# A change to a kernel

A Trainium2 kernel in Tile. Each change is traced through the code before it is run; then its result is given, and at the end why.

## The inputs

From the reference program:

~~~python
D_MODEL = 1024
BATCH = 1
SEQ = 2048
DEPTH = 1
GRID_W = 64
NA_HEADS = 8
NA_HEAD_DIM = 64
D_ATTN = NA_HEADS * NA_HEAD_DIM
NA_KH = 8
NA_KW = 16
Q_BLOCK_W = 16
K_BLOCK_W = 2 * NA_KW
N_COL_BLOCKS = GRID_W // Q_BLOCK_W
CONV_CH = 512
CONV_K = 31
D_FF = 2816
FFN_CONV_K = 3
D_IN = 3 * D_ATTN + 2 * CONV_CH + 2 * D_MODEL
EPS = 1e-6
NEG = -1e30
kernel_name = "hybrid_natten_conformer_convffn_block"
_drawn_inputs = setup_inputs
def setup_inputs(seed: int = 0) -> dict:
    key = jax.random.key(seed)
    ks = jax.random.split(key, 20)
    n = jax.random.normal
    f32 = jnp.float32
    L = DEPTH
    return {
        "x": n(ks[0], (BATCH, SEQ, D_MODEL), f32),
        "norm1_g": 1.0 + 0.05 * n(ks[1], (L, D_MODEL), f32),
        "w_in": n(ks[2], (L, D_MODEL, D_IN), f32) * D_MODEL ** -0.5,
        "b_in": 0.01 * n(ks[3], (L, D_IN), f32),
        "rpb": 0.1 * n(ks[4], (L, NA_HEADS, 2 * NA_KH - 1, 2 * NA_KW - 1), f32),
        "w_na_out": n(ks[5], (L, D_ATTN, D_MODEL), f32) * D_ATTN ** -0.5,
        "conv_dw_w": n(ks[6], (L, CONV_K, CONV_CH), f32) * CONV_K ** -0.5,
        "conv_dw_b": 0.01 * n(ks[7], (L, CONV_CH), f32),
        "conv_ln_g": 1.0 + 0.05 * n(ks[8], (L, CONV_CH), f32),
        "conv_ln_b": 0.01 * n(ks[9], (L, CONV_CH), f32),
        "w_conv_out": n(ks[10], (L, CONV_CH, D_MODEL), f32) * CONV_CH ** -0.5,
        "w_out": n(ks[11], (L, D_MODEL, D_MODEL), f32) * D_MODEL ** -0.5,
        "norm2_g": 1.0 + 0.05 * n(ks[12], (L, D_MODEL), f32),
        "w_up": n(ks[13], (L, D_MODEL, 2 * D_FF), f32) * D_MODEL ** -0.5,
        "ffn_dw_w": n(ks[14], (L, FFN_CONV_K, 2 * D_FF), f32) * FFN_CONV_K ** -0.5,
        "ffn_dw_b": 0.01 * n(ks[15], (L, 2 * D_FF), f32),
        "w_down": n(ks[16], (L, D_FF, D_MODEL), f32) * D_FF ** -0.5,
        "norm_f_g": 1.0 + 0.05 * n(ks[17], (D_MODEL,), f32),
    }
def setup_inputs(seed=0):
    import zlib
    import numpy as np
    out = dict(_drawn_inputs(seed))
    spreads = {}
    factors = {'b_in': 8.0,
     'rpb': 7.15,
     'conv_dw_b': 8.0,
     'conv_ln_g': 2.821,
     'conv_ln_b': 8.0,
     'ffn_dw_b': 7.514}
    for name, (base, spread) in spreads.items():
        noise = np.random.default_rng([zlib.crc32(name.encode()), seed]).standard_normal(out[name].shape)
        drawn = base * np.exp(spread * noise) if base else spread * noise
        out[name] = __import__('jax').numpy.asarray(drawn.astype(out[name].dtype))
    for name, factor in factors.items():
        out[name] = (out[name] * factor).astype(out[name].dtype)
    return out
~~~

## The kernel

This version passes the check below. Parts that the changes do not touch are left out, as marked.

~~~python
import itertools
from contextlib import ExitStack
import numpy as np
import concourse.bacc as _bacc
import concourse.bass as bass
import concourse.tile as tile
from concourse import mybir
from concourse.bass_utils import run_bass_kernel_spmd as _run
from concourse.masks import make_identity
F32 = mybir.dt.float32
F32R = mybir.dt.float32r
BF16 = mybir.dt.bfloat16
# ... lines 13 to 15 left out
PSUM = bass.MemoryType.PSUM
DRAM = bass.MemoryType.DRAM
S = 2048
D = 1024
KC = D // 128
HALF = 1024
# ... lines 22 to 24 left out
FF = 2816
NF = FF // 128
EPS = 1e-6
NEG = -1e30
BIG = 3.0e38
COL_START = (0, 8, 24, 32)
# ... lines 31 to 33 left out
BANKS = (
    ((0, ((0, 0),)), (1, ((0, 1), (1, 0)))),
    ((2, ((0, 2), (1, 1))), (3, ((1, 2), (2, 0)))),
    ((4, ((1, 3), (2, 1))), (5, ((2, 2), (3, 0)))),
    ((6, ((2, 3), (3, 1))), (7, ((3, 2),))),
)
C_BIN, C_G1, C_G2, C_DWB, C_LNG, C_LNB, C_FFB = 0, 36, 44, 52, 56, 60, 64
# ... lines 41 to 53 stand in the diff
        for q in range(16):
            cs = min(max(16 * n + q - 8, 0), 48)
            for c in range(32):
                if cs <= COL_START[n] + c < cs + 16:
                    m[:, q, PATTERN[n], c] = 0.0
    return m.reshape(128, 96)
class Block:
    def __init__(self, tc, ctx, a):
        self.tc, self.nc, self.ctx, self.a = tc, tc.nc, ctx, a
    def T(self, shape, dtype=F32, name="t"):
        tag = self.tags.get(name, "e")
        return self.tp.tile(shape, dtype, name=name, tag=tag, bufs=self.bufs[tag])
    def split(self, hi, lo, src):
        self.nc.scalar.activation(hi, src, AF.Copy)
        self.nc.vector.tensor_tensor(lo, src, hi.bitcast(F32), op=ALU.subtract)
    def split_weights(self, raw):
        wh = self.wp.tile([128, 8, 128], F32R, name="wh", tag="wh")
        wl = self.wp.tile([128, 8, 128], F32R, name="wl", tag="wl")
        self.split(wh, wl, raw)
        return wh, wl
    def raw(self, *shape):
        return self.wp.tile(list(shape) or [128, 8, 128], F32, name="wraw", tag="wraw", bufs=NRAW)
    def col(self, base, i):
        return self.cols[:, base + i : base + i + 1]
    def rsqrt(self, y, v, t):
        nc = self.nc
        nc.vector.tensor_scalar(y.bitcast(I32), v.bitcast(I32), 1, None, ALU.arith_shift_right)
        nc.vector.tensor_scalar(y.bitcast(I32), y.bitcast(I32), -1.0, float(0x5F3759DF), ALU.mult, ALU.add)
        nc.vector.tensor_scalar(v, v, -0.5, None, ALU.mult)
        for _ in range(3):
            if y.shape[-1] == 1:
                nc.vector.scalar_tensor_tensor(t, y, y, v, ALU.mult, ALU.mult)
            else:
                nc.vector.tensor_tensor(t, y, y, op=ALU.mult)
                nc.vector.tensor_tensor(t, t, v, op=ALU.mult)
            nc.vector.scalar_tensor_tensor(y, t, 1.5, y, ALU.add, ALU.mult)
    def rstd(self, ms, n):
        v, r, t = [self.sp.tile([128, 1], F32, name=x, tag=x) for x in ("v", "r", "rt")]
# ... lines 92 to 99 stand in the diff
    def constants(self):
        nc, a = self.nc, self.a
        cp = self.cp
        self.ident = cp.tile([128, 128], F32, name="ident")
        make_identity(nc, self.ident)
# ... lines 105 to 108 left out
        self.ones = cp.tile([128, 128], F32R, name="ones")
        one = self.T([128, 128], name="one")
# ... lines 111 to 117 left out
            ps = self.pp.tile([128, 512], F32, name="pt", tag="pt")
# ... lines 119 to 138 left out
    def bias_tables(self):
        nc, a = self.nc, self.a
        self.bd = self.dp.tile([HEADS, 3, 128, 1280], F32, name="bd")
        pad = self.dp.tile([8, 15, 64], F32, name="rpad")
# ... lines 143 to 148 stand in the diff
        nc.sync.dma_start(pad.rearrange("h r c -> (h r) c"), z)
        for q in range(16):
# ... lines 151 to 163 stand in the diff
            )
            nc.vector.tensor_copy(e[:, 7:15], f[:, 3:11])
            nc.sync.dma_start(full[:, n], f)
            nc.sync.dma_start(ext[:, n], e)
            yield
# ... lines 169 to 175 left out
        for n in (2, 1, 0):
            for qr in range(8):
# ... lines 178 to 182 left out
                    put(n, qr, 256, 4, ev, 0)
                if qr <= 4:
                    put(n, qr, 896, 12, ev, 7 - qr)
                else:
# ... lines 187 to 197 stand in the diff
            g = self.col(gcol, kc)
            nc.scalar.activation(hi, ps[:, :n], AF.Copy, scale=g)
            nc.vector.scalar_tensor_tensor(lo, ps[:, :n], g, hi.bitcast(F32), ALU.mult, ALU.subtract)
            yield
    def x_tiles(self, t0, n, tile):
        xs = [tile() for _ in range(n)]
        for i, x in enumerate(xs):
# ... lines 205 to 211 stand in the diff
        yield from self.transposed(xs, C_G1, lambda kc: [X[kc][:, o + c : o + c + w] for o in (0, 512)])
    def matmuls(self, w, X):
        wh, wl = w
        ps = self.pp.tile([128, 512], F32, name="mm", tag="mm")
        mm = self.nc.tensor.matmul
        for kc in range(KC):
            mm(ps, wh[:, kc], X[kc][:, 0:512], start=kc == 0, stop=False)
            yield
# ... lines 220 to 222 left out
            yield
        return ps
    def w_in(self, chunk):
        raw = self.raw()
        w = self.a["w_in"][0].rearrange("(k p) c -> p k c", p=128)
        self.nc.sync.dma_start(raw, w[:, :, chunk * 128 : chunk * 128 + 128])
        return self.split_weights(raw)
    def piece(self, chunk, w, X, t0):
# ... lines 231 to 237 stand in the diff
            for b in range(2):
                yield from self.piece(i, w, X[b], half * HALF + b * 512)
    def pair(self, i, j, X, half):
        ws = [(i, self.w_in(i)), (j, self.w_in(j))]
        for b in range(2):
            gens = [self.piece(c, w, X[b], half * HALF + b * 512) for c, w in ws]
            for _ in range(KC):
# ... lines 245 to 251 left out
    def end_q(self, chunk, ps, t0):
# ... lines 253 to 260 left out
        hi = self.T([128, 4, 128], F32R, name="qh")
        lo = self.T([128, 4, 128], F32R, name="ql")
# ... lines 263 to 267 left out
    def end_k(self, chunk, ps, t0):
        nc = self.nc
        b = self.col(C_BIN, chunk)
        hi = self.T([128, 512], F32R, name="kh")
        lo = self.T([128, 512], F32R, name="kl")
        nc.scalar.activation(hi, ps, AF.Identity, bias=b)
# ... lines 274 to 277 left out
    def end_v(self, chunk, ps, t0):
        nc = self.nc
        v = self.T([128, 512], name="vT")
        nc.scalar.activation(v, ps, AF.Identity, bias=self.col(C_BIN, chunk))
        def rest():
            pt = self.pp.tile([128, 512], F32, name="pt", tag="s")
# ... lines 284 to 286 left out
            for j in range(2):
                o = self.T([128, 2, 2, 2, 64], F32R, name="vs")
                x = pv[:, 2 * j : 2 * j + 2]
                nc.scalar.activation(o[:, :, :, 0, :], x, AF.Copy)
                nc.vector.tensor_tensor(o[:, :, :, 1, :], x, o[:, :, :, 0, :].bitcast(F32), op=ALU.subtract)
                t = t0 + j * 256
                c = (chunk - 8) * 256
                nc.sync.dma_start(
# ... lines 295 to 300 stand in the diff
        t = self.T([128, 512], name="sig")
        nc.scalar.activation(t, ps, AF.Tanh, scale=0.5, bias=self.bhalf[:, chunk : chunk + 1])
        nc.vector.tensor_scalar(t, t, 0.5, 0.5, ALU.mult, ALU.add)
        self.sig[t0] = t
    def end_a(self, chunk, ps, t0):
        nc = self.nc
        t = self.sig.pop(t0)
        nc.vector.scalar_tensor_tensor(t, ps, self.col(C_BIN, chunk), t, ALU.add, ALU.mult)
# ... lines 309 to 313 left out
        nc.scalar.activation(t, ps, AF.Tanh, scale=0.5, bias=self.bhalf[:, chunk : chunk + 1])
        i = chunk - 20
        nc.sync.dma_start(self.gs[i // 8, (i % 8) * 128 : (i % 8) * 128 + 128, t0 : t0 + 512], t)
    def conv(self, t0, n):
        nc = self.nc
        lo, hi = max(t0 - 15, 0), min(t0 + n + 15, S)
        off = lo - (t0 - 15)
        for i in range(4):
# ... lines 322 to 328 left out
            acc = self.cvp.tile([128, n], F32, name="acc", tag="acc")
            w = lambda k: self.dw[:, k * 4 + i : k * 4 + i + 1]
            nc.vector.tensor_scalar(acc, u[:, 0:n], w(0), self.col(C_DWB, i), ALU.mult, ALU.add)
            for k in range(1, TAPS):
                nc.vector.scalar_tensor_tensor(acc, u[:, k : k + n], w(k), acc, ALU.mult, ALU.add)
                if k % 2 == 0:
                    yield
            nc.sync.dma_start(self.ys[rows, t0 : t0 + n], acc)
            yield
    def channel_mean(self, hi, lo):
        ps = self.pp.tile([128, 512], F32, name="pt", tag="pt")
# ... lines 340 to 414 stand in the diff
        if n == 0:
            if h % 2 == 0:
                state["att"] = P.tile([128, S], F32, name="att", tag="att", bufs=1)
            ks = state["ks"] = P.tile([128, S], F32R, name="ks", tag="ks")
# ... lines 419 to 430 left out
        return dict(state, h=h, n=n, probs=[])
    def att_scores(self, u):
        nc, P = self.nc, self.atp
        kv = u["ks"].rearrange("p (r c) -> p r c", c=64)
        q, bias, st = u["q"], u["bias"], COL_START[u["n"]]
        for rt in range(4):
# ... lines 437 to 439 left out
            for s in range(2):
                nc.tensor.matmul(
                    ps[:, :w],
                    q[:, s * 512 + rt * 128 : s * 512 + rt * 128 + 128],
                    kv[:, r0 : r0 + nr, st : st + 32],
                    start=s == 0,
                    stop=s == 1,
                )
            b0, bw = BIAS_COLS[rt]
# ... lines 449 to 499 stand in the diff
        nc.vector.tensor_tensor(
            att[mine].rearrange("p (r c) -> p r c", c=64)[:, :, n * 16 : n * 16 + 16],
            ot[mine].rearrange("p (r c) -> p r c", c=16),
# ... lines 503 to 509 stand in the diff
                hi = self.T([128, 512], F32R, name="ah")
                lo = self.T([128, 512], F32R, name="al")
                self.split(hi, lo, att[:, qd * 512 : qd * 512 + 512])
                for s, x in ((0, hi), (1, lo)):
                    nc.sync.dma_start(self.at[ch, qd, s, :], x.bitcast(F32))
    def flush(self):
# ... lines 516 to 534 stand in the diff
            return [[pool.tile([128, w], F32R, name="act", tag="act") for _ in range(KC)] for _ in range(2)]
        def drain(*gens):
            for g in gens:
                for _ in g:
# ... lines 539 to 545 stand in the diff
                X0 = acts(xp, 1024)
                first = self.pair(16, 12, X0, 0)
                h0 = self.hT(X0[0], 0, xs[0])
                for _ in range(3):
                    next(h0)
                next(first)
                xs.append(self.x_tiles(512, 4, tile))
                self.mix(itertools.islice(first, 95), (chain(h0, self.hT(X0[1], 0, xs[1])), 6 * MM_US))
                for _ in first:
                    pass
# ... lines 556 to 597 stand in the diff
                    t = self.ap.tile([128, 1028], F32R, name="act", tag="act")
                    nc.sync.dma_start(
# ... lines 600 to 622 stand in the diff
                nc.scalar.activation(m[:, 0:512], t[:, 0], AF.Copy, scale=0.5)
                nc.vector.scalar_tensor_tensor(
# ... lines 625 to 694 stand in the diff
            for kc in kcs:
                for x, y in ((0, 0), (0, 1), (1, 0)):
                    for b in range(3):
                        mm(
                            ps[:, b, 0:344],
                            w[x][:, kc],
                            H[kc][y][:, 342 * b : 342 * b + 344],
# ... lines 702 to 724 stand in the diff
                    c = self.fp.tile([128, 3, 342], F32, name=f"c{e}", tag=f"c{e}", bufs=2 - e)
                    tap = lambda k: self.fw[:, k * 2 * NF + ch : k * 2 * NF + ch + 1]
                    nc.scalar.activation(c, ps[:, :, 1:343], AF.Identity, scale=tap(1), bias=self.col(C_FFB, ch))
                    nc.vector.scalar_tensor_tensor(c, ps[:, :, 0:342], tap(0), c, ALU.mult, ALU.add)
                    nc.vector.scalar_tensor_tensor(c, ps[:, :, 2:344], tap(2), c, ALU.mult, ALU.add)
                    conv.append(c.rearrange("p b t -> p (b t)")[:, 0:HALF])
# ... lines 731 to 738 left out
        def down_group(j, G):
            W = []
            for e in range(2):
                wh = self.fp.tile([128, D], F32R, name="wdh", tag="wdh", bufs=3)
                wl = self.fp.tile([128, D], F32R, name="wdl", tag="wdl", bufs=3)
                raw = self.raw(128, D)
# ... lines 745 to 747 left out
            for tt in range(8):
                tok = slice(tt * 128, tt * 128 + 128)
                for nh in range(2):
                    c = slice(nh * 512, nh * 512 + 512)
                    ps = self.fps.tile([128, 512], F32, name="dn", tag="dn")
                    for e in range(2):
                        (gh, gl), (wh, wl) = G[e], W[e]
                        mm(ps, gh[:, tok], wh[:, c], start=e == 0, stop=False)
                        mm(ps, gh[:, tok], wl[:, c], start=False, stop=False)
                        mm(ps, gl[:, tok], wh[:, c], start=False, stop=e == 1)
                    nc.vector.tensor_tensor(acc[tt][:, c], ps, acc[tt][:, c], op=ALU.add)
# ... lines 759 to 771 stand in the diff
            k["reuse_waits"] = "tile"
        return self.tc.tile_pool(name=name, bufs=bufs, **k)
    def run(self):
        tc, nc, ctx = self.tc, self.nc, self.ctx
        pool = lambda c, *args, **k: c.enter_context(self.pool(*args, **k))
        self.dp = pool(ctx, "dram", 1, space=DRAM)
        dt = lambda name, shape: self.dp.tile(shape, F32, name=name)
        self.hs = dt("hs", [8, 2, 128, 1024])
        self.qs = dt("qs", [512, 4, 2, 512])
        self.ks = dt("ks", [512, 2, S])
        self.vs = dt("vs", [S, 1024])
        self.us = dt("us", [CC, S])
        self.gs = dt("gs", [2, D, S])
        self.ys = dt("ys", [CC, S])
        self.cs = dt("cs", [CC, 4, 2, 512])
        self.at = dt("at", [512, 4, 2, 512])
# ... lines 788 to 798 stand in the diff
        with ExitStack() as c:
            self.pp = _Psum(pool(c, "psb", 1, space=PSUM), {"mm": 2, "s": 2, "pt": 2})
            self.tp, self.tags, self.bufs = pool(c, "tb", 1), TAGS_B, BUFS_B
            self.wop = pool(c, "wo", 1)
            self.phase_b()
        with ExitStack() as c:
            self.fp = pool(c, "f", 1)
            self.fps = pool(c, "fps", 2, space=PSUM)
            self.gf = self.fp.tile([128, D], F32, name="gf")
# ... lines 808 to 822 stand in the diff
]
def kernel(**inputs):
    nc = _bacc.Bacc("TRN2", target_bir_lowering=False, num_devices=1)
# ... lines 826 to 837 left out
~~~

## The check

Each version is built for the chip and then run in the instruction-level simulator with its race detector on. The run must end, and the outputs must be finite and agree with the reference within bounds. A version can fail by a data race, a semaphore race, a deadlock, NaN or inf, wrong values, a read of memory that it has not written, or a refusal by the build. The simulator fills memory that was never written with NaN and refuses most reads of bytes that still belong to an earlier tile. Tile gives a tile its slot at its first write; tiles of one tag take their slots in the order in which the code first writes them, while other ready work may be reordered; a deadlock over slots is found when the kernel is built. The race detector takes semaphore waits and drains, with what follows from them, as order. Queue order serves between TensorE's matmuls and transposes, except in the row-tile case below; on another engine it does not order a compute instruction's write after an earlier compute instruction's read, whatever the distance. It also counts as data races, when nothing orders them, two engines on one PSUM bank and 32-partition quadrant, reads included; two matmuls from different row tiles of one tiling mode into one bank and quadrant; and two Pool instructions in which different Q7 cores both read or both write the same 16 partitions, the cores being counted from each operand's start partition. A wait on an engine's compute instruction covers its earlier compute instructions. Most reads of SBUF or PSUM bytes last written under another tensor's name are refused, padding included.

## Change 1, to the kernel above

~~~diff
--- before.py
+++ after.py
@@ -41,13 +41,13 @@
 NACT = 16
 NRAW = 3
 MM_US = 0.216
-CV_A, ATT_P, LN_A = 3.4, 0.54, 2
+CV_A, CV_T, ATT_P, LN_A, LN_P = 3.4, 8.0, 0.52, 4, 9.0
+E_A, AV_LAG, LN_B = 10, 2, 4.5
 _LN = ("y", "sq", "lt", "ch", "cl", "yh", "yl", "sh", "sl")
-TAGS_A = {n: "x" for n in (*_LN, "x", "re", "rt", "colsrc", "one")}
-BUFS_A = {"x": 5, "e": 6}
-TAGS_B = {"gt": "gt", "x": "x", "y": "y", "sq": "y", "lt": "y", "lv": "lv", "lr": "lr"}
-TAGS_B |= {n: "st" for n in ("h2", "ch", "cl", "yh", "yl", "sh", "sl")}
-BUFS_B = {"gt": 2, "x": 3, "y": 2, "lv": 1, "lr": 1, "st": 3}
+TAGS_A = {}
+BUFS_A = {"e": E_A}
+TAGS_B = {"gt": "gt", "x": "x", "lv": "lv", "lr": "lr", "h2": "h2"} | {n: "l" for n in _LN}
+BUFS_B = {"gt": 2, "x": 4, "l": 7, "lv": 1, "lr": 1, "h2": 4}
 def column_mask():
     m = np.full((HEADS, 16, 3, 32), NEG, np.float32)
     for n in (0, 1, 3):
@@ -92,8 +92,7 @@
         self.nc.vector.tensor_scalar(v, ms, 1.0 / n, EPS, ALU.mult, ALU.add)
         self.rsqrt(r, v, t)
         return r
-    def sumsq(self, x):
-        junk = self.sp.tile([128, D], BF16, name="junk", tag="junk", bufs=1)
+    def sumsq(self, x, junk):
         ms = self.sp.tile([128, 1], F32, name="ms", tag="ms")
         self.nc.scalar.activation(junk, x, AF.Square, accum_out=ms)
         return ms
@@ -143,6 +142,15 @@
         rtd = self.dp.tile([3, 16, 120, 32], F32, name="rtd")
         full = self.dp.tile([128, 3, 15, 32], F32, name="rfull")
         ext = self.dp.tile([128, 3, 23, 32], F32, name="rext")
+        pad3 = self.T([128, 48], name="zero")
+        nc.vector.memset(pad3, 0.0)
+        for c, w in ((0, 1), (S + 1, 3)):
+            for s in range(2):
+                nc.sync.dma_start(
+                    self.h2[s, :, :, c : c + w].rearrange("k p t -> p k t"),
+                    pad3[:, s * 24 : s * 24 + 8 * w].rearrange("p (k t) -> p k t", t=w),
+                )
+        yield
         z = self.T([120, 64], name="rz")
         nc.vector.memset(z, 0.0)
         nc.sync.dma_start(z[:, 16:47], a["rpb"].rearrange("o h r c -> (o h r) c"))
@@ -151,13 +159,17 @@
             nc.sync.dma_start(
                 rtd[:, q], bass.AP(pad.tensor, pad.offset + 15 - q, [[8, 3], [64, 120], [1, 32]])
             )
+            if q % 2:
+                yield
         m = self.T([128, 3, 32], name="rm")
         nc.sync.dma_start(m.rearrange("p n c -> p (n c)"), a["mask"])
         for n in range(3):
             f = self.T([128, 15, 32], name="rt")
             for h in range(HEADS):
                 nc.sync.dma_start(f[h * 16 : h * 16 + 16], rtd[n, :, h * 15 : h * 15 + 15, :])
-            e = self.T([128, 23, 32], name="re")
+                if h % 2:
+                    yield
+            e = self.xt.tile([128, 23, 32], F32, name="re", tag="xt")
             nc.vector.memset(e, NEG)
             nc.vector.scalar_tensor_tensor(
                 f, f, 8.0, m[:, n : n + 1, :].broadcast_to([128, 15, 32]), ALU.mult, ALU.add
@@ -187,11 +199,11 @@
                     put(n, qr, 896, 4, ev, 0)
                     put(n, qr, 1024, 8, fv, 7 - qr)
                 yield
-    def transposed(self, xs, gcol, dst):
+    def transposed(self, xs, gcol, dst, tags=("s", "pt")):
         nc = self.nc
         n = len(xs) * 128
         for kc in range(KC):
-            ps = self.pp.tile([128, 512], F32, name="pt", tag=("s", "pt")[kc % 2])
+            ps = self.pp.tile([128, 512], F32, name="pt", tag=tags[kc % 2])
             for i, x in enumerate(xs):
                 nc.tensor.transpose(ps[:, i * 128 : i * 128 + 128], x[:, kc * 128 : kc * 128 + 128], self.ident)
             hi, lo = dst(kc)
@@ -205,7 +217,8 @@
             self.nc.sync.dma_start(x, self.a["x"][0, t0 + i * 128 : t0 + i * 128 + 128, :])
         return xs
     def hT(self, X, c, xs):
-        rs = [self.rstd(self.sumsq(x), D) for x in xs]
+        junk = lambda: self.xt.tile([128, D], BF16, name="junk", tag="junk", bufs=1)
+        rs = [self.rstd(self.sumsq(x, junk()), D) for x in xs]
         for x, r in zip(xs, rs):
             self.nc.vector.tensor_scalar(x, x, r, None, ALU.mult)
         w = len(xs) * 128
@@ -231,7 +244,8 @@
         ps = yield from self.matmuls(w, X)
         kind = ("q", "k", "v", "a", "b")[chunk // 4] if chunk < 20 else "g"
         getattr(self, "end_" + kind)(chunk, ps, t0)
-        self.done.add((chunk, t0))
+        if kind != "v":
+            self.done.add((chunk, t0))
     def chunks(self, ids, X, half):
         for i in ids:
             w = self.w_in(i)
@@ -295,6 +309,7 @@
                     self.vs[t : t + 256, c : c + 256].rearrange("(t p) c -> p t c", p=128),
                     o.rearrange("p t h s c -> p t (h s c)").bitcast(F32),
                 )
+            self.done.add((chunk, t0))
         self.later.append(rest)
     def end_b(self, chunk, ps, t0):
         nc = self.nc
@@ -340,75 +355,81 @@
         for j, t in enumerate((hi, lo)):
             for c in range(4):
                 self.nc.tensor.matmul(
-                    ps[:, :256], self.ones, t[:, c], start=(j == 0 and c == 0), stop=(j == 1 and c == 3)
+                    ps[:, :128], self.ones, t[:, c], start=(j == 0 and c == 0), stop=(j == 1 and c == 3)
                 )
-        return ps
-    def layernorm(self, p):
+        return ps[:, 0:128]
+    def layernorm(self, p, ahead=False):
         nc = self.nc
-        t0 = p * 256
-        y = self.T([128, 4, 256], name="y")
-        nc.sync.dma_start(y, self.ys[:, t0 : t0 + 256].rearrange("(c p) t -> p c t", p=128))
-        yh = self.T([128, 4, 256], F32R, name="yh")
-        yl = self.T([128, 4, 256], F32R, name="yl")
+        T = lambda name, dt=F32: self.T([128, 4, 128], dt, name=name)
+        all4 = lambda x: x.rearrange("p (o t) -> p o t", o=1).broadcast_to([128, 4, 128])
+        def load(p):
+            y = self.Y[p] = T("y")
+            nc.sync.dma_start(y, self.ys[:, p * 128 : p * 128 + 128].rearrange("(c p) t -> p c t", p=128))
+        if p not in self.Y:
+            load(p)
+            yield
+        y = self.Y.pop(p)
+        yh, yl = T("yh", F32R), T("yl", F32R)
         self.split(yh, yl, y)
         yield
         mu = self.channel_mean(yh, yl)
-        nc.vector.tensor_tensor(
-            y, y, mu[:, 0:256].rearrange("p (o t) -> p o t", o=1).broadcast_to([128, 4, 256]), op=ALU.subtract
-        )
+        nc.vector.tensor_tensor(y, y, all4(mu), op=ALU.subtract)
         yield
-        sq = self.T([128, 4, 256], name="sq")
+        sq, sh, sl = T("sq"), T("sh", F32R), T("sl", F32R)
         nc.scalar.activation(sq, y, AF.Square)
-        sh = self.T([128, 4, 256], F32R, name="sh")
-        sl = self.T([128, 4, 256], F32R, name="sl")
         self.split(sh, sl, sq)
+        if ahead:
+            load(p + 1)
         yield
         var = self.channel_mean(sh, sl)
-        v = self.T([128, 2, 256], name="lv")
-        r = self.T([128, 1, 256], name="lr")
-        nc.vector.tensor_scalar(v[:, 0], var[:, 0:256], EPS, None, ALU.add)
-        self.rsqrt(r[:, 0], v[:, 0], v[:, 1])
-        nc.vector.tensor_tensor(
-            y, y, r.broadcast_to([128, 4, 256]), op=ALU.mult
-        )
+        v = self.T([128, 2, 128], name="lv")
+        r = self.T([128, 128], name="lr")
+        nc.vector.tensor_scalar(v[:, 0], var, EPS, None, ALU.add)
+        self.rsqrt(r, v[:, 0], v[:, 1])
+        nc.vector.tensor_tensor(y, y, all4(r), op=ALU.mult)
         for c in range(4):
             nc.vector.tensor_scalar(y[:, c], y[:, c], self.col(C_LNG, c), self.col(C_LNB, c), ALU.mult, ALU.add)
-        t = self.T([128, 4, 256], name="lt")
+        t = T("lt")
         nc.scalar.activation(t, y, AF.Tanh, scale=0.5)
         yield
         nc.vector.scalar_tensor_tensor(t, t, 1.0, y, ALU.add, ALU.mult)
-        hi = self.T([128, 4, 256], F32R, name="ch")
-        lo = self.T([128, 4, 256], F32R, name="cl")
+        hi, lo = T("ch", F32R), T("cl", F32R)
         nc.scalar.activation(hi, t, AF.Copy, scale=0.5)
         nc.vector.scalar_tensor_tensor(lo, t, 0.5, hi.bitcast(F32), ALU.mult, ALU.subtract)
-        qd, off = p // 2, (p % 2) * 256
+        qd, off = p // 4, p % 4 * 128
         for s, x in ((0, hi), (1, lo)):
             nc.sync.dma_start(
-                self.cs[:, qd, s, off : off + 256].rearrange("(c p) t -> p c t", p=128), x.bitcast(F32)
+                self.cs[:, qd, s, off : off + 128].rearrange("(c p) t -> p c t", p=128), x.bitcast(F32)
             )
         yield
     def attention(self):
         units = [(h, n) for h in range(HEADS) for n in range(4)]
-        state = {}
-        cur, scores = None, iter(())
+        state, todo = {}, []
+        cur = None
         for u in [*units, None]:
-            nxt = None
+            nxt, scores = None, iter(())
             if u:
                 need = {(c + u[0] // 2, t0) for c in (0, 4, 8) for t0 in range(0, S, 512)}
                 while not need <= self.done:
                     yield
-                self.flush()
                 nxt = self.att_loads(*u, state)
                 scores = self.att_scores(nxt)
                 yield
-            for k, _ in enumerate(self.att_values(cur) if cur else ()):
+            for bank in range(4 if cur else 0):
+                todo.append((cur, bank, *self.att_transpose(cur, bank)))
                 yield
-                if k in (1, 3, 5, 6):
-                    next(scores, None)
+                if len(todo) > AV_LAG:
+                    self.att_values(*todo.pop(0))
                     yield
+                for _ in scores:
+                    yield
+                    break
             for _ in scores:
                 yield
             cur = nxt
+        for t in todo:
+            self.att_values(*t)
+            yield
     def att_loads(self, h, n, state):
         nc, P = self.nc, self.atp
         rows = slice(h * 64, h * 64 + 64)
@@ -449,51 +470,48 @@
             t = P.tile([128, 512], F32, name="ts", tag="ts")
             mx = self.sp.tile([128, 1], F32, name="mx", tag="mx")
             nc.vector.tensor_tensor_reduce(t[:, :w], ps[:, :w], bias[:, b0 : b0 + bw], -0.125, BIG, ALU.add, ALU.min, mx)
-            p = P.tile([128, w], F32, name="p", tag=f"p{rt}", bufs=1)
+            p = P.tile([128, w], F32, name="p", tag=f"p{rt}")
             sm = self.sp.tile([128, 1], F32, name="sm", tag="sm")
             nc.scalar.activation(p, t[:, :w], AF.Exp, bias=mx, scale=-1.0, accum_out=sm)
             rc = self.sp.tile([128, 1], F32, name="rc", tag="rc")
             nc.vector.reciprocal(rc, sm)
-            nc.scalar.activation(p, p, AF.Copy, scale=rc)
+            nc.vector.tensor_scalar(p, p, rc, None, ALU.mult)
             u["probs"].append(p)
             yield
-    def att_values(self, u):
+    def att_transpose(self, u, bank):
+        nc, P = self.nc, self.atp
+        pt = self.pp.tile([128, 512], F32, name="pt", tag="pt")
+        parts = [x for _, ps in BANKS[bank] for x in ps]
+        for i, (rt, ch) in enumerate(parts):
+            nc.tensor.transpose(
+                pt[:, i * 128 : i * 128 + 128], u["probs"][rt][:, ch * 128 : ch * 128 + 128], self.ident
+            )
+        c = len(parts) * 128
+        ph = P.tile([128, 512], F32R, name="ph", tag="ph", bufs=AV_LAG + 1)
+        pl = P.tile([128, 512], F32R, name="pl", tag="pl", bufs=AV_LAG + 1)
+        self.split(ph[:, :c], pl[:, :c], pt[:, :c])
+        return ph, pl
+    def att_values(self, u, bank, ph, pl):
         nc, P = self.nc, self.atp
         h, n, v, att = u["h"], u["n"], u["v"], u["att"]
-        ot = self.pp.tile([128, 512], F32, name="ot", tag="ot")
-        def av(bank, ph, pl):
-            c = 0
-            for g, parts in bank:
-                q0, wq = parts[0][0] * 128, len(parts) * 128
-                for s, x in ((0, ph), (1, pl)):
-                    nc.tensor.matmul(
-                        ot[:, q0 : q0 + wq],
-                        v[:, g],
-                        x[:, c : c + wq],
-                        start=(g == 0 and s == 0),
-                        stop=(g == 7 and s == 1),
-                        skip_group_check=True,
-                    )
-                c += wq
-        todo = None
-        for bank in BANKS:
-            pt = self.pp.tile([128, 512], F32, name="pt", tag="pt")
-            c = 0
-            for g, parts in bank:
-                for rt, ch in parts:
-                    nc.tensor.transpose(
-                        pt[:, c : c + 128], u["probs"][rt][:, ch * 128 : ch * 128 + 128], self.ident
-                    )
-                    c += 128
-            ph = P.tile([128, 512], F32R, name="ph", tag="ph")
-            pl = P.tile([128, 512], F32R, name="pl", tag="pl")
-            self.split(ph[:, :c], pl[:, :c], pt[:, :c])
-            yield
-            if todo:
-                av(*todo)
-                yield
-            todo = (bank, ph, pl)
-        av(*todo)
+        if bank == 0:
+            u["ot"] = self.pp.tile([128, 512], F32, name="ot", tag="ot")
+        ot = u["ot"]
+        c = 0
+        for g, parts in BANKS[bank]:
+            q0, wq = parts[0][0] * 128, len(parts) * 128
+            for s, x in ((0, ph), (1, pl)):
+                nc.tensor.matmul(
+                    ot[:, q0 : q0 + wq],
+                    v[:, g],
+                    x[:, c : c + wq],
+                    start=(g == 0 and s == 0),
+                    stop=(g == 7 and s == 1),
+                    skip_group_check=True,
+                )
+            c += wq
+        if bank < 3:
+            return
         mine, other = (slice(0, 64), slice(64, 128)) if h % 2 == 0 else (slice(64, 128), slice(0, 64))
         tmp = P.tile([128, 512], F32, name="tmp", tag="ts")
         nc.scalar.activation(tmp[mine], ot[other], AF.Copy)
@@ -503,7 +521,6 @@
             tmp[mine].rearrange("p (r c) -> p r c", c=16),
             op=ALU.add,
         )
-        yield
         if h % 2 == 1 and n == 3:
             ch = slice((h // 2) * 128, (h // 2) * 128 + 128)
             for qd in range(4):
@@ -516,19 +533,20 @@
         while self.later:
             self.later.pop(0)()
     def mix(self, main, *sides):
-        due = [0.0] * len(sides)
+        self.sides = [[gen, period, 0.0] for gen, period in sides]
         for _ in main:
             if self.later and self.wait > 0:
                 self.wait -= 1
             elif self.later:
                 self.later.pop(0)()
                 self.wait = 12
-            for n, (gen, period) in enumerate(sides):
-                due[n] += MM_US
-                while due[n] >= period:
-                    due[n] -= period
-                    next(gen, None)
+            for side in self.sides:
+                side[2] += MM_US
+                while side[2] >= side[1]:
+                    side[2] -= side[1]
+                    next(side[0], None)
     def phase_a(self):
+        self.Y = {}
         self.later, self.wait, self.sig, self.done = [], 12, {}, set()
         chain = itertools.chain
         def acts(pool, w):
@@ -539,7 +557,7 @@
                     pass
             self.flush()
         with self.tc.manual_schedule(engines={mybir.EngineType.PE}):
-            with self.pool("x0", 16) as xp:
+            with self.pool("x0", 16) as xp, self.pool("xt", 4) as self.xt:
                 tile = lambda: self.ap.tile([128, 1028], F32, name="act", tag="act")[:, :D]
                 xs = [self.x_tiles(0, 4, tile)]
                 self.constants()
@@ -556,42 +574,41 @@
                 X1 = acts(self.ap, 1028)
                 def half1():
                     for t in range(0, 8, 2):
-                        xs = self.x_tiles(HALF + t * 128, 2, lambda: self.T([128, D], name="x"))
+                        xs = self.x_tiles(HALF + t * 128, 2, lambda: self.xt.tile([128, D], F32, name="x", tag="xt"))
                         yield from self.hT(X1[t // 4], t % 4 * 128, xs)
                 h1, bt = half1(), self.bias_tables()
                 self.mix(self.chunks((17, 13, 18, 14, 19, 15), X0, 0), (h1, 1.6))
                 drain(h1)
-                self.mix(self.chunks((16, 12, 17, 13, 18, 14, 19, 15), X1, 1), (bt, 3.0))
+                self.mix(self.chunks((16, 12, 17, 13, 18, 14, 19, 15), X1, 1), (bt, 6.0))
                 cv = chain(self.conv(0, 1024), self.conv(1024, 1024))
-                self.mix(self.chunks((*range(12), *range(20, 36)), X0, 0), (cv, CV_A), (bt, 3.0))
+                self.mix(self.chunks((*range(12), *range(20, 36)), X0, 0), (cv, CV_A), (bt, 6.0))
                 drain(bt)
             with self.pool("att", 2) as self.atp:
                 att = self.attention()
-                ln = (None for p in range(LN_A) for _ in self.layernorm(p))
+                ln = (None for p in range(LN_A) for _ in self.layernorm(p, p < LN_A - 1))
                 self.mix(self.chunks((0, 4, 8, 20), X1, 1), (cv, CV_A))
                 rest = (21, 22, 1, 5, 9, 23, 24, 25, 26, 2, 6, 10, 27, 28, 29, 3, 7, 11, 30, 31, 32, 33)
-                self.mix(self.chunks(rest, X1, 1), (att, ATT_P), (cv, 4.0), (ln, 12.0))
+                self.mix(self.chunks(rest, X1, 1), (att, ATT_P), (cv, CV_T), (ln, LN_P))
                 drain(att)
                 self.mix(self.pair(34, 35, X1, 1))
                 drain(cv, ln)
     def phase_b(self):
         nc, a = self.nc, self.a
         mm = nc.tensor.matmul
-        woh, wol = [], []
-        def load_wo():
-            w = a["w_out"][0].rearrange("(k p) c -> p k c", p=128)
-            for i in range(KC):
+        woh, wol, pre = [], [], {}
+        wna = a["w_na_out"][0].rearrange("(k p) c -> p k c", p=128)
+        wcv = a["w_conv_out"][0].rearrange("(k p) c -> p k c", p=128)
+        wo = a["w_out"][0].rearrange("(k p) c -> p k c", p=128)
+        def load_wo(n):
+            for i in range(len(woh), len(woh) + n):
                 raw = self.raw(128, D)
-                nc.sync.dma_start(raw, w[:, i, :])
+                nc.sync.dma_start(raw, wo[:, i, :])
                 hi = self.wop.tile([128, D], F32R, name="woh", tag=f"woh{i}")
                 lo = self.wop.tile([128, D], F32R, name="wol", tag=f"wol{i}")
                 self.split(hi, lo, raw)
                 woh.append(hi)
                 wol.append(lo)
-        wna = a["w_na_out"][0].rearrange("(k p) c -> p k c", p=128)
-        wcv = a["w_conv_out"][0].rearrange("(k p) c -> p k c", p=128)
-        ln = (None for p in range(LN_A, 8) for _ in self.layernorm(p))
-        for qd in range(4):
+        def load_z(qd):
             Z = []
             for src in (self.at, self.cs):
                 for kc in range(4):
@@ -600,23 +617,44 @@
                         t[:, :1024].bitcast(F32), src[kc * 128 : kc * 128 + 128, qd].rearrange("p s t -> p (s t)")
                     )
                     Z.append(t)
-            M = []
-            for d in range(8):
+            return Z
+        def load_w(i):
+            if i < 32:
+                c = slice(i % 8 * 128, i % 8 * 128 + 128)
                 raw = self.raw()
-                nc.sync.dma_start(raw[:, 0:4], wna[:, :, d * 128 : d * 128 + 128])
-                nc.sync.dma_start(raw[:, 4:8], wcv[:, :, d * 128 : d * 128 + 128])
-                wh, wl = self.split_weights(raw)
-                t = self.T([128, 2, 512], name="gt")
+                nc.sync.dma_start(raw[:, 0:4], wna[:, :, c])
+                nc.sync.dma_start(raw[:, 4:8], wcv[:, :, c])
+                pre["raw", i] = raw
+        def load_gate(i):
+            if i < 32:
+                qd, d = i // 8, i % 8
+                t = pre["gt", i] = self.T([128, 2, 512], name="gt")
                 nc.sync.dma_start(
                     t, self.gs[:, d * 128 : d * 128 + 128, qd * 512 : qd * 512 + 512].rearrange("a p t -> p a t")
                 )
+        def load_x(t):
+            if t < 16:
+                x = self.T([128, D], name="x")
+                nc.sync.dma_start(x, a["x"][0, t * 128 : t * 128 + 128, :])
+                pre["x", t] = x
+        def merged(qd, Z, M):
+            for d in range(8):
+                i = qd * 8 + d
+                load_w(i + 2)
+                if i + 1 < 32:
+                    pre["w", i + 1] = self.split_weights(pre.pop(("raw", i + 1)))
+                wh, wl = pre.pop(("w", i))
                 ps = self.pp.tile([128, 2, 512], F32, name="mm", tag="mm")
                 for br in range(2):
                     for k in range(4):
                         kc = br * 4 + k
                         mm(ps[:, br], wh[:, kc], Z[kc][:, 0:512], start=k == 0, stop=False)
+                        yield
                         mm(ps[:, br], wh[:, kc], Z[kc][:, 512:1024], start=False, stop=False)
+                        yield
                         mm(ps[:, br], wl[:, kc], Z[kc][:, 0:512], start=False, stop=k == 3)
+                        yield
+                t = pre.pop(("gt", i))
                 nc.vector.scalar_tensor_tensor(t, t, 1.0, ps, ALU.add, ALU.mult)
                 nc.vector.tensor_tensor(t[:, 0], t[:, 0], t[:, 1], op=ALU.add)
                 m = self.ap.tile([128, 1028], F32R, name="act", tag="act")
@@ -625,70 +663,100 @@
                     m[:, 512:1024], t[:, 0], 0.5, m[:, 0:512].bitcast(F32), ALU.mult, ALU.subtract
                 )
                 M.append(m)
-                if d < 5:
-                    next(ln, None)
-                    next(ln, None)
-                if qd == 0 and d == 0:
-                    load_wo()
-            for g in range(2):
-                xs = []
-                for i in range(2):
-                    tt = g * 2 + i
+                load_gate(i + 2)
+                if qd == 0:
+                    load_wo(1)
+        def main():
+            Z = load_z(0)
+            for i in range(2):
+                load_w(i)
+                load_gate(i)
+            pre["w", 0] = self.split_weights(pre.pop(("raw", 0)))
+            for qd in range(4):
+                M, xs = [], []
+                yield from merged(qd, Z, M)
+                if qd < 3:
+                    Z = load_z(qd + 1)
+                else:
+                    self.H = [self.h_pair(0, kc) for kc in range(3)]
+                load_x(qd * 4)
+                load_x(qd * 4 + 1)
+                for tt in range(4):
                     t0 = qd * 512 + tt * 128
-                    x = self.T([128, D], name="x")
-                    nc.sync.dma_start(x, a["x"][0, t0 : t0 + 128, :])
                     ps = self.pp.tile([128, 2, 512], F32, name="mm", tag="mm")
                     for kc in range(KC):
                         mh = M[kc][:, tt * 128 : tt * 128 + 128]
                         ml = M[kc][:, 512 + tt * 128 : 640 + tt * 128]
-                        for nh in range(2):
-                            c = slice(nh * 512, nh * 512 + 512)
-                            mm(ps[:, nh], mh, woh[kc][:, c], start=kc == 0, stop=False)
-                            mm(ps[:, nh], mh, wol[kc][:, c], start=False, stop=False)
-                        for nh in range(2):
-                            c = slice(nh * 512, nh * 512 + 512)
-                            mm(ps[:, nh], ml, woh[kc][:, c], start=False, stop=kc == KC - 1)
+                        for l, r in ((mh, woh), (mh, wol), (ml, woh)):
+                            for nh in range(2):
+                                mm(
+                                    ps[:, nh],
+                                    l,
+                                    r[kc][:, nh * 512 : nh * 512 + 512],
+                                    start=kc == 0 and l is mh and r is woh,
+                                    stop=kc == KC - 1 and l is ml,
+                                )
+                                yield
+                    x = pre.pop(("x", qd * 4 + tt))
                     nc.vector.tensor_tensor(x, ps.rearrange("p b t -> p (b t)"), x, op=ALU.add)
                     nc.sync.dma_start(self.x2[t0 : t0 + 128, :], x)
-                    r = self.rstd(self.sumsq(x), D)
-                    nc.vector.tensor_scalar(x, x, r, None, ALU.mult)
-                    xs.append(x)
-                st = []
-                def dst(kc):
-                    if kc % 4 == 0:
-                        st.append([self.T([128, 4, 256], F32R, name="h2") for _ in range(2)])
-                    return [t[:, kc % 4] for t in st[-1]]
-                for _ in self.transposed(xs, C_G2, dst):
-                    pass
-                t0 = qd * 512 + g * 256
-                for k in range(2):
-                    for s in range(2):
-                        nc.sync.dma_start(
-                            self.h2[s, k * 4 : k * 4 + 4, :, 1 + t0 : 257 + t0].rearrange("k p t -> p k t"),
-                            st[k][s].bitcast(F32),
-                        )
+                    r = self.rstd(self.sumsq(x, ps.rearrange("p b t -> p (b t)")), D)
+                    y = x
+                    if qd == 3 and tt >= 2:
+                        y = self.ap.tile([128, 1028], F32, name="act", tag="act")[:, :D]
+                    nc.vector.tensor_scalar(y, x, r, None, ALU.mult)
+                    xs.append(y)
+                    if tt < 2:
+                        load_x(qd * 4 + tt + 2)
+                    if tt == 1:
+                        self.sides.append([self.h2_tiles(xs[0:2], t0 - 128), 1.9, -4.0])
+                if qd < 3:
+                    self.sides.append([self.h2_tiles(xs[2:4], t0 - 128), 2.4, -4.0])
+            self.h2_rest = xs[2:4]
+        ln = (None for p in range(LN_A, 16) for _ in self.layernorm(p, p < 15))
+        self.mix(main(), (ln, LN_B))
+        for side in self.sides:
+            for _ in side[0]:
+                pass
+    def h2_tiles(self, xs, t0, n=2, tile=None):
+        st = []
+        def dst(kc):
+            if kc % n == 0:
+                st[:] = [tile(s) if tile else self.T([128, n, 256], F32R, name="h2") for s in "hl"]
+            return [t[:, kc % n] for t in st]
+        for kc, _ in enumerate(self.transposed(xs, C_G2, dst, ("s", "s"))):
+            if kc % n == n - 1:
+                for s in range(2):
+                    self.nc.sync.dma_start(
+                        self.h2[s, kc - n + 1 : kc + 1, :, 1 + t0 : 257 + t0].rearrange("k p t -> p k t"),
+                        st[s].bitcast(F32),
+                    )
+            yield
+    def h_pair(self, half, kc):
+        pair = []
+        for s in range(2):
+            t = self.ap.tile([128, 1028], F32R, name="act", tag="act")
+            c = half * HALF
+            self.h_load = self.nc.sync.dma_start(t.bitcast(F32), self.h2[s, kc, :, c : c + 1028])
+            pair.append(t)
+        return pair
     def phase_f(self, half):
         nc, a = self.nc, self.a
         mm = nc.tensor.matmul
         t0 = half * HALF
-        H = []
-        for kc in range(KC):
-            pair = []
-            for s in range(2):
-                t = self.ap.tile([128, 1028], F32R, name="act", tag="act")
-                if half == 0:
-                    nc.sync.dma_start(t[:, 1:1028].bitcast(F32), self.h2[s, kc, :, 1:1028])
-                    nc.vector.tensor_copy(t[:, 0:1], self.zero[:, 0:1])
-                else:
-                    nc.sync.dma_start(t[:, 0:1025].bitcast(F32), self.h2[s, kc, :, 1024:2049])
-                    nc.vector.tensor_copy(t[:, 1025:1028], self.zero)
-                pair.append(t)
-            H.append(pair)
+        H = self.H
+        self.H = []
+        def load_H(n):
+            while len(H) < n:
+                H.append(self.h_pair(half, len(H)))
+            return self.h_load
+        h_last = [load_H(8 if half else 6)]
         acc = []
-        for tt in range(8):
-            x = self.fp.tile([128, D], F32, name="acc", tag="acc", bufs=8)
-            nc.sync.dma_start(x, self.x2[t0 + tt * 128 : t0 + tt * 128 + 128, :])
-            acc.append(x)
+        def load_acc():
+            for tt in range(8):
+                x = self.fp.tile([128, D], F32, name="acc", tag="acc", bufs=8)
+                nc.sync.dma_start(x, self.x2[t0 + tt * 128 : t0 + tt * 128 + 128, :])
+                acc.append(x)
         up = a["w_up"][0].rearrange("(k p) c -> p k c", p=128)
         dn = a["w_down"][0].rearrange("(k p) c -> p k c", p=128)
         def up_mms(ps, w, kcs):
@@ -702,23 +770,39 @@
                             start=kc == 0 and x == 0 and y == 0,
                             stop=kc == KC - 1 and x == 1,
                         )
+        raws = []
+        def up_raw(n):
+            for i in range(len(raws), min(n, 2 * NF)):
+                raw = self.raw()
+                ch = i % 2 * NF + i // 2
+                nc.sync.dma_start(raw, up[:, :, ch * 128 : ch * 128 + 128])
+                raws.append(raw)
         def up_group(j):
             G = []
             for f in (2 * j, 2 * j + 1):
                 pw = []
                 for e in range(2):
                     ch = e * NF + f
-                    raw = self.raw()
-                    nc.sync.dma_start(raw, up[:, :, ch * 128 : ch * 128 + 128])
-                    w = self.split_weights(raw)
+                    up_raw(2 * f + e + 2)
+                    w = self.split_weights(raws[2 * f + e])
                     ps = self.fps.tile([128, 3, 512], F32, name="up", tag="up")
                     pw.append((ps, w))
                     if f or half:
                         up_mms(ps, w, range(KC))
                 if not (f or half):
-                    for k in (0, 4):
-                        for ps, w in pw:
-                            up_mms(ps, w, range(k, k + 4))
+                    for ps, w in pw:
+                        up_mms(ps, w, range(0, 3))
+                    self.pp = _Psum(self.fps, {"s": 2, "pt": 2}, "dn")
+                    tile = lambda s: self.fp.tile([128, HALF], F32R, name="g" + s, tag="g" + s, bufs=4).rearrange(
+                        "p (k t) -> p k t", k=4
+                    )
+                    for _ in self.h2_tiles(self.h2_rest, S - 256, 4, tile):
+                        pass
+                    h_last.append(load_H(8))
+                    for ps, w in pw:
+                        up_mms(ps, w, range(3, 6))
+                    for ps, w in pw:
+                        up_mms(ps, w, range(6, 8))
                 conv = []
                 for e in range(2):
                     ch, ps = e * NF + f, pw[e][0]
@@ -759,13 +843,17 @@
         last = None
         for j in range(NF // 2):
             G = up_group(j)
+            if j == 0:
+                with self.tc.issue_after(h_last[-1].ins):
+                    load_acc()
             if last:
                 down_group(j - 1, last)
             last = G
         down_group(NF // 2 - 1, last)
         for tt in range(8):
-            r = self.rstd(self.sumsq(acc[tt]), D)
-            nc.vector.scalar_tensor_tensor(acc[tt], acc[tt], r, self.gf, ALU.mult, ALU.mult)
+            junk = self.fp.tile([128, D], BF16, name="junk", tag="junk")
+            r = self.rstd(self.sumsq(acc[tt], junk), D)
+            (nc.gpsimd if half and tt in (0, 2, 4, 6) else nc.vector).scalar_tensor_tensor(acc[tt], acc[tt], r, self.gf, ALU.mult, ALU.mult)
             nc.sync.dma_start(a["out"][0, t0 + tt * 128 : t0 + tt * 128 + 128, :], acc[tt])
     def pool(self, name, bufs, **k):
         if k.get("space") != DRAM:
@@ -788,11 +876,11 @@
         self.x2 = dt("x2", [S, D])
         self.h2 = dt("h2", [2, 8, 128, S + 4])
         self.cp = pool(ctx, "const", 1)
-        self.sp = pool(ctx, "small", 6)
+        self.sp = pool(ctx, "small", 5)
         self.wp = pool(ctx, "w", 2)
         self.ap = pool(ctx, "act", NACT)
         with ExitStack() as c:
-            self.pp = _Psum(pool(c, "psa", 1, space=PSUM), {"mm": 3, "s": 2, "pt": 2, "ot": 1})
+            self.pp = _Psum(pool(c, "psa", 1, space=PSUM), {"mm": 2, "s": 2, "pt": 2, "ot": 2})
             self.tp, self.tags, self.bufs = pool(c, "ta", 1), TAGS_A, BUFS_A
             self.cvp = pool(c, "conv", 1)
             self.phase_a()
@@ -808,15 +896,13 @@
             nc.sync.dma_start(
                 self.gf, self.a["norm_f_g"].rearrange("(o d) -> o d", o=1).broadcast_to([128, D])
             )
-            self.zero = self.fp.tile([128, 3], F32, name="zero")
-            nc.vector.memset(self.zero, 0.0)
             for half in range(2):
                 self.phase_f(half)
 class _Psum:
-    def __init__(self, pool, bufs):
-        self._tile, self._bufs = pool.tile, bufs
+    def __init__(self, pool, bufs, tag=None):
+        self._pool, self._bufs, self._tag = pool, bufs, tag
     def tile(self, shape, dtype, name, tag):
-        return self._tile(shape, dtype, name=name, tag=tag, bufs=self._bufs[tag])
+        return self._pool.tile(shape, dtype, name=self._tag or name, tag=self._tag or tag, bufs=self._bufs[tag])
 _INS = [
     "x", "norm1_g", "w_in", "b_in", "rpb", "w_na_out", "conv_dw_w", "conv_dw_b", "conv_ln_g", "conv_ln_b",
     "w_conv_out", "w_out", "norm2_g", "w_up", "ffn_dw_w", "ffn_dw_b", "w_down", "norm_f_g",
~~~

### Trace

1. Hunks in order.
- Constants: LN pieces shrink and `LN_A` becomes 4. New are `CV_T`=8.0, `LN_P`=9.0, `LN_B`=4.5, `AV_LAG`=2, `E_A`=10, and the tag maps change.
- `sumsq` takes `junk` from its caller.
- `bias_tables`: zero columns of `h2` are written, with more yields; `re` moves to pool `xt`.
- `transposed`: PSUM tags become a parameter. `hT`: junk comes from `xt`.
- `piece`/`end_v`: the `done` mark for v moves into `rest`.
- `channel_mean`/`layernorm`: 128 tokens a piece, 16 pieces, prefetch through `self.Y`, `cs` addressed by `p // 4`.
- Attention: split into `att_transpose` and `att_values` with a lag of 2 banks; `ot` gets 2 banks.
- `mix`: sides are a mutable list.
- `phase_b`: generators `merged` and `main`; `load_z`, `load_w`, `load_gate`, `load_x`; layernorm becomes a side of period `LN_B`; h2 transposes become sides.
- `phase_f`: H is preloaded, the last h2 tiles are made in group 0, `up_raw` prefetches, Pool does part of the final scaling.
- `run`: `small` 5, PSUM counts, `zero` removed, `_Psum` gets a fixed tag.

2. PSUM space. Phase A uses mm 2 + s 2 + pt 2 + ot 2 = 8 banks. Phase B has mm tiles of 2 banks × 2, plus s 2 and pt 2, which is 8. Phase F has up 3 × 2 plus dn 2, which is 8, and the new `_Psum(self.fps, {"s": 2, "pt": 2}, "dn")` reuses tag `dn` with 2. The space fits.

3. Attention order. Does `todo` keep banks in order per unit? With lag 2, bank 0 of a unit is valued after bank 2 is transposed, and banks 2 and 3 of the old unit are popped during banks 0 and 1 of the next. `u["ot"]` is stored per unit, and two `ot` banks exist. `ph`/`pl` have `AV_LAG + 1` = 3 slots: three are live just before the pop, which happens before the fourth is written. The `start=(g == 0 and s == 0)` flag stands at the first matmul of the bank, as before. At the odd head's last unit, the writes of `at` occur when bank 3 is valued, and the tail loop drains `todo`. This holds.

4. V data. `self.done.add((chunk, t0))` now follows the DMA into `vs` inside `rest`. `attention` no longer flushes, but it waits on `need <= self.done`, and `mix` pops `later` after each wait of 12 steps. The read is therefore traced after the write.

5. `h2` edge columns. Column 0 and columns 2049 to 2051 are zeroed: `for c, w in ((0, 1), (S + 1, 3))`. `h_pair` reads `c : c + 1028`, that is 0..1027 or 1024..2051. All edge bytes have a writer in phase A.

6. `h2` body for the early H. `self.H = [self.h_pair(0, kc) ...]` runs after `merged(3)`. It needs tokens 0..1026. Tokens 1024..1279 come from the side appended at qd 2, tt 1: period 1.9 from -4.0, eighth step at 4 + 8 × 1.9 = 19.2 µs = 89 yields. After the append 96 yields of tt 2 and 3 remain, then 192 of `merged(3)`. It is finished in time.

7. `act` slots, 16. Z takes 8 and M takes 8. At qd 3, H takes 6 of Z's slots and the two `y` tiles take the other 2. Phase F then takes 6 of M's slots for kc 3..5, and the last 4 tiles use M's last 2 plus the two `y` slots, which are free after `h2_tiles(self.h2_rest, ...)`. The count closes.

8. Layernorm against `load_z`. `cs` quarter qd is written by pieces 4·qd to 4·qd+3: `qd, off = p // 4, p % 4 * 128`. Phase A runs `range(LN_A)` = pieces 0..3 and drains them, so `load_z(0)` has its data. Is quarter 1 written before `load_z(1)` is traced?
- Yields per piece: after the split, after the subtraction of mu, after sq, after tanh and after the `cs` DMAs, so 5. Piece 4 has one more, because `self.Y` has no entry for it (`ahead` was false at piece 3). Pieces 4..7 need 21 steps.
- `merged(0)` yields 8 d × 2 br × 4 k × 3 = 192 times. `mix` adds `MM_US` = 0.216 each time, 41.5 µs in all. With period 4.5 that is 9 steps.
- After `merged(0)`, `main` runs `Z = load_z(qd + 1)` with no yield between. At 9 steps only piece 4 is stored (step 6), and piece 5 stands after its sq step. Pieces 5, 6 and 7 have not issued their DMAs into `cs[:, 1, s, 128:512]`.

9. Could another line fill the gap? The removed code called `next(ln, None)` twice for each `d < 5`: 10 steps a quarter for two 256-token pieces of 5 yields, which is exactly the requirement. The new code has nothing like it. The loop `for side in self.sides` drains only after `mix` ends. `load_z` waits on nothing and tests no completion set. The final yields do not help: the count can be off by one step, while 12 are missing.

10. Later quarters. `load_z(2)` stands at 576 yields = 124 µs, 27 steps, against 41 needed. `load_z(3)` stands at 960 yields = 207 µs, 46 steps, against 61 needed. Every one is late. Over 1536 yields (331 µs, 73 steps) the side does finish, so nothing is dropped; the writes simply come after the reads.

11. Does dependency tracking repair this? Dependencies follow the traced order of accesses. A load traced before the store becomes a read before a write, and the later store waits for it. The load `t[:, :1024].bitcast(F32), src[kc * 128 ..., qd]` for `self.cs` thus reads DRAM scratch `cs` at quarter 1, columns 128..511 of both s, that no instruction has written. Those bytes are NaN in the simulator. No queue order is involved; the fault is certain on every schedule.

12. Remaining places. `sumsq` in `main` writes its junk into `ps`, fp32 in PSUM by ScalarE, a 4-byte write, which the Trainium skill's PSUM page allows; the preceding VectorE read of `ps` is tracked on that tile. The Pool `scalar_tensor_tensor` takes `acc`, `r` and `gf`, all in SBUF, so the no-PSUM rule for GpSimd is kept. `raws[2 * f + e]` has up to 2 or 3 raws in flight plus those of `down_group`, against `NRAW` 3; `up_raw` is traced before the split but each earlier raw is already consumed, so no cycle appears.

13. Weighing. No build-time space, PSUM or slot failure was found. The certain fault is the period 4.5 of the layernorm side: `load_z(1)` reads three quarters of `cs` quarter 1 before any write. The forecast is a read of never-written memory.

Verdict before the run: it reads memory that it has not written, or goes out of bounds (chance of passing: 4 in 100).

### Result

The version was refused by the build.

~~~text
ValueError: I-24468: Engine Pool is invalid for TensorScalarPtr instruction. Must be DVE. A scalar_tensor_tensor runs only on the Vector engine (DVE), and the compiler refuses the program. Use nc.vector.scalar_tensor_tensor
  line 921, in kernel: Block(tc, ctx, args).run()
  line 900, in run: self.phase_f(half)
  line 856, in phase_f: (nc.gpsimd if half and tt in (0, 2, 4, 6) else nc.vector).scalar_tensor_tensor(acc[tt], acc[tt], r, self.gf, ALU.mult, ALU.mult)
~~~

## Trying a fix

The build refuses a `TensorScalarPtr` on Pool: at line 856 `scalar_tensor_tensor` goes to `nc.gpsimd` when `half` is 1 and `tt` is 0, 2, 4 or 6. Step 12 weighed only the memory of its operands, not the engine of the instruction. The other printed calls use `nc.vector`. A repair needs forms that each engine has: VectorE multiplies by `r`, Pool multiplies two tensors by `self.gf`, so Pool keeps a share. Behind it stands the fault of step 8: `load_z(1)` is traced after 9 side steps where pieces 4 to 7 need 21. With `LN_A` at 8, phase A stores quarters 0 and 1; then `load_z(2)` has 27 steps for 21 and `load_z(3)` 46 for 41. Pieces 4 to 7 need only `conv(0, 1024)`, as pieces 0 to 3 do.

~~~diff
--- before.py
+++ after.py
@@ -42,5 +42,5 @@
 NRAW = 3
 MM_US = 0.216
-CV_A, CV_T, ATT_P, LN_A, LN_P = 3.4, 8.0, 0.52, 4, 9.0
+CV_A, CV_T, ATT_P, LN_A, LN_P = 3.4, 8.0, 0.52, 8, 9.0
 E_A, AV_LAG, LN_B = 10, 2, 4.5
 _LN = ("y", "sq", "lt", "ch", "cl", "yh", "yl", "sh", "sl")
@@ -854,5 +854,9 @@
             junk = self.fp.tile([128, D], BF16, name="junk", tag="junk")
             r = self.rstd(self.sumsq(acc[tt], junk), D)
-            (nc.gpsimd if half and tt in (0, 2, 4, 6) else nc.vector).scalar_tensor_tensor(acc[tt], acc[tt], r, self.gf, ALU.mult, ALU.mult)
+            if half and tt in (0, 2, 4, 6):
+                nc.vector.tensor_scalar(acc[tt], acc[tt], r, None, ALU.mult)
+                nc.gpsimd.tensor_tensor(acc[tt], acc[tt], self.gf, op=ALU.mult)
+            else:
+                nc.vector.scalar_tensor_tensor(acc[tt], acc[tt], r, self.gf, ALU.mult, ALU.mult)
             nc.sync.dma_start(a["out"][0, t0 + tt * 128 : t0 + tt * 128 + 128, :], acc[tt])
     def pool(self, name, bufs, **k):
~~~

Pool now gets a plain two-tensor multiply in SBUF, every operand starting at partition 0, and Tile orders it after the VectorE multiply. Each quarter of `cs` is stored before its `load_z` is traced. The new risk is phase A: layernorm pieces left over at the end of `mix` hold a few of the 10 slots of tag `e` while `pair(34, 35, ...)` runs. That seems to fit; a fault in left-out lines remains possible. Chance of passing: 80 in 100.

The patched version passed the check.

The run confirms that the build accepts a plain `tensor_tensor` on Pool and that both hunks together pass; the patched version was not run on a chip. The refusal is cured. Pool keeps four tiles, but their fused instruction is given up for two, and pieces 4 to 7 leave phase B. No run tested `LN_A` = 8 alone. `load_z` still tests no completion, so for quarters 2 and 3 its order rests on the step counts; quarters 0 and 1 are drained in phase A.

## Why change 1 failed

The deciding rule comes from the builder's message: a `scalar_tensor_tensor` runs only on the Vector engine. The Trainium skill's GPSIMD page bars PSUM operands, but `acc[tt]`, `r` and `self.gf` all lie in SBUF, so that rule is not what failed. Before the change every such call in the final scaling went to `nc.vector`, and this protected the line.

On a chip. The build refuses this version, so no program exists and nothing reaches a chip.

The trace in hindsight. Step 12 went wrong. It had the deciding line, noted that the operands are in SBUF, and treated the absence of PSUM as enough. Whether Pool accepts `scalar_tensor_tensor` at all was never asked. Every other such call shown uses `nc.vector`. That was a warning, though the rule itself had to be known.

Step 13 then listed space, PSUM and slots as the build-time dangers, left out whether the engine accepts the instruction, and ranked a run-time fault first.

Steps 8 to 11 name a second fault, which the refused build could not show. The recount agrees with them: 9 steps against 21 before `load_z(1)`. The patched version raises `LN_A` together with the Pool repair, so no run showed this fault by itself.

Step 12 is also loose on `NRAW`: when `up_raw` adds raw i+1, raw i is not yet split, so two are pending, not "each earlier raw is already consumed".

To carry over. When a change moves an instruction to another engine, here from `nc.vector` to `nc.gpsimd`, check first that the new engine accepts that instruction at all, and only then its operands' memories.
